# A change to a kernel

A Trainium2 kernel in raw Bass. Each change is traced through the code before it is run; then its result is given, and at the end why.

## The inputs

From the reference program:

~~~python
D_MODEL = 1024
BATCH = 1
SEQ = 512
DEPTH = 1
RET_HEADS = 8
RET_DK = 64
RET_DV = 128
RET_CHUNK = 128
DIFF_HEADS = 8
DIFF_DK = 64
DIFF_DV = 2 * DIFF_DK
Q_BLOCK = 128
EPS = 1e-6
RET_QK = RET_HEADS * RET_DK
RET_V = RET_HEADS * RET_DV
DIFF_QK = DIFF_HEADS * 2 * DIFF_DK
DIFF_V = DIFF_HEADS * DIFF_DV
IN_SPLITS = (RET_QK, RET_QK, RET_V, RET_V, DIFF_QK, DIFF_QK, DIFF_V, DIFF_V, D_MODEL, D_MODEL)
N_IN = 2 * RET_QK + 2 * RET_V + 2 * DIFF_QK + 2 * DIFF_V + 2 * D_MODEL
D_MIX = D_MODEL
A_HEAD_DIM = 64
A_HEADS = (D_MIX // 2) // A_HEAD_DIM
A_WIDTH = A_HEADS * A_HEAD_DIM
DILATED_PATTERNS = ((128, 1), (512, 4), (2048, 16))
BLOCK = 128
B_HEADS = 8
QK_NOPE_DIM = 64
QK_ROPE_DIM = 32
V_HEAD_DIM = (D_MIX - A_WIDTH) // B_HEADS
B_WIDTH = B_HEADS * V_HEAD_DIM
Q_LORA_RANK = 256
KV_LORA_RANK = 128
ROPE_THETA = 10000.0
REL_BUCKETS = 32
REL_MAX_DISTANCE = 2048
IN_COLS = sum(IN_SPLITS_2)
_drawn_inputs = setup_inputs
def setup_inputs(seed=0):
    out = dict(first_inputs(seed))
    for name, value in second_inputs(seed + 1).items():
        if name != "x":
            out[name + "_2"] = value
    return out
def setup_inputs(seed=0):
    import zlib
    import numpy as np
    out = dict(_drawn_inputs(seed))
    spreads = {}
    factors = {'norm_g': 3.206,
     'ret_norm_g': 8.0,
     'diff_q_norm_g': 8.0,
     'diff_k_norm_g': 8.0,
     'diff_lq1': 200.0,
     'diff_lk1': 53.648,
     'diff_lq2': 8.0,
     'diff_lk2': 8.0,
     'diff_sub_norm_g': 8.0,
     'rel_bias_2': 8.0,
     'norm_gain_2': 6.105,
     'a_q_gain_2': 8.0,
     'a_k_gain_2': 8.0,
     'q_c_gain_2': 8.0,
     'kv_c_gain_2': 8.0,
     'qn_gain_2': 8.0,
     'qr_gain_2': 8.0,
     'kn_gain_2': 8.0,
     'kr_gain_2': 8.0}
    for name, (base, spread) in spreads.items():
        noise = np.random.default_rng([zlib.crc32(name.encode()), seed]).standard_normal(out[name].shape)
        drawn = base * np.exp(spread * noise) if base else spread * noise
        out[name] = __import__('jax').numpy.asarray(drawn.astype(out[name].dtype))
    for name, factor in factors.items():
        out[name] = (out[name] * factor).astype(out[name].dtype)
    return out
~~~

## The kernel

This version passes the check below. Parts that the changes do not touch are left out, as marked.

~~~python
from contextlib import ExitStack
import numpy as np
import concourse.bass as bass
from concourse import mybir
F32 = mybir.dt.float32
F32R = mybir.dt.float32r
I32 = mybir.dt.int32
ALU = mybir.AluOpType
ACT = mybir.ActivationFunctionType
AX = mybir.AxisListType
P = 128
S = 512
D = 1024
# ... lines 14 to 17 left out
RH, RDK, RDV = 8, 64, 128
H, DK, DV = 8, 64, 128
N_IN = 9216
A_W = 512
QL, KVL, ROPE, NOPE = 256, 128, 32, 64
IN2 = 4 * A_W + QL + KVL + ROPE + A_W
LAM_INIT = 0.8 - 0.6
MLA_K = NOPE + ROPE
RAW_SLOTS, CHUNK = 2, 2
SPLIT_SLOTS = 4
NCOL = 44
# ... lines 29 to 55 left out
NG = len(GROUPS)
NK = [g[3] for g in GROUPS]
SLAB0 = [sum(NK[:i]) for i in range(NG)]
GROUP_OF = [g for g in range(NG) for _ in range(NK[g])]
CHUNKS = [(g, k, min(CHUNK, NK[g] - k)) for g in range(NG) for k in range(0, NK[g], CHUNK)]
CHUNK_OF = [c for c, (_, _, n) in enumerate(CHUNKS) for _ in range(n)]
CHUNK_START = [SLAB0[g] + k for g, k, _ in CHUNKS]
# ... lines 63 to 67 left out
G_QD, G_DIFF, G_DIFF0, G_DIFF1 = 10, 13, 13, 19
HEAD_NORM = {10: 0, 11: 1024, 14: 512, 15: 1536, 25: 0, 26: 512}
TURNED = {G_RET_OUT: 8, G_DIFF_OUT: 16}
TURN0 = {g: KD * i for i, g in enumerate(TURNED)}
# ... lines 72 to 86 stand in the diff
    n = s - RET_SLAB
    return divmod(n, 4) if 0 <= n < RET_STEPS else (None, None)
def in_diff(g):
    return G_DIFF0 <= g <= G_DIFF1
HEAD_STEPS = 3 * (4 * H + 2) + 1
HEADS_FIRST = 23
def heads_slot_of(g, k):
    return TT * (SLAB0[g] + k - SLAB0[G_VALUES])
# ... lines 95 to 156 left out
def build(nc, a):
    with ExitStack() as ctx:
        def sb(name, shape, dt, scope=ctx):
            return scope.enter_context(nc.sbuf_tensor(name, shape, dt))
        def sem(name):
            return ctx.enter_context(nc.semaphore(name))
        with ExitStack() as scope:
            ret_f = sb("ret_f", [P, 2, 2, S], F32, scope)
            st_f = sb("st_f", [P, 2, 3, P], F32, scope)
            kd_f = sb("kd_f", [P, 2, 3, P], F32, scope)
        x_sb = sb("x_sb", [P, TT, D], F32)
        hT_hi = sb("hT_hi", [P, KD, S], F32R)
        hT_lo = sb("hT_lo", [P, KD, S], F32R)
# ... lines 170 to 173 left out
        with ExitStack() as scope:
            z_sb = sb("z_sb", [P, TT, 3072], F32, scope)
        with ExitStack() as scope:
            oT_hi = sb("oT_hi", [P, KD, S], F32R, scope)
            oT_lo = sb("oT_lo", [P, KD, S], F32R, scope)
            sg_sb = sb("sg_sb", [P, KD, S], F32, scope)
        with ExitStack() as scope:
            sb("o_place", [P, 2 * KD, S], F32R, scope)
            m_hi = sb("m_hi", [P, KD // 2, S], F32R, scope)
            m_lo = sb("m_lo", [P, KD // 2, S], F32R, scope)
        with ExitStack() as scope:
            z_ret = sb("z_ret", [P, TT, 2048], F32, scope)
        sb("z_place", [P, TT, 3072], F32)
# ... lines 187 to 196 stand in the diff
            cT_hi = sb("cT_hi", [P, 3, S], F32R, scope)
            cT_lo = sb("cT_lo", [P, 3, S], F32R, scope)
            rms_row = sb("rms_row", [P, S], F32, scope)
        with ExitStack() as scope:
            prob = sb("prob", [P, 2, 2, S], F32, scope)
        sb("c_place", [P, 7, S], F32)
        pT = sb("pT", [P, 2, 2, S], F32)
        bias = sb("bias", [P, 3, S], F32)
        dist = sb("dist", [P, S], F32)
# ... lines 206 to 208 left out
        cols = sb("cols", [P, NCOL], F32)
        small = sb("small", [P, 36], F32)
        rope_g = sb("rope_g", [P, 2, ROPE], F32)
        lam_v = sb("lam_v", [P, 4, DK], F32)
# ... lines 213 to 236 left out
        rms_dram = nc.dram_tensor("rms_dram", [2, S], F32)
        Z = [ctx.enter_context(nc.psum_tensor(f"Z{i}", [P, 512], F32)) for i in range(4)]
        A = [ctx.enter_context(nc.psum_tensor(f"A{i}", [P, 512], F32)) for i in range(4)]
        kdec_c, qdec_c, chunk_c, freq_c = small[:, 0:8], small[:, 8:16], small[:, 16:20], small[:, 20:36]
        rms_ready, rms_out, rms_in_row = sem("rms_ready"), sem("rms_out"), sem("rms_in_row")
        mix_tanh, m_high, m_low = sem("mix_tanh"), sem("m_high"), sem("m_low")
        x2_high, x2_low, x2_square, x2_sum, x2_mm = (sem(n) for n in ("x2_high", "x2_low", "x2_square", "x2_sum", "x2_mm"))
        pair_out, pair_gated, pair_hi, pair_lo = sem("pair_out"), sem("pair_gated"), sem("pair_hi"), sem("pair_lo")
        h_turned, h_qk, h_mm, h_max, h_exp = sem("h_turned"), sem("h_qk"), sem("h_mm"), sem("h_max"), sem("h_exp")
        h_inv, h_pt, h_pt_out, h_o = sem("h_inv"), sem("h_pt"), sem("h_pt_out"), sem("h_o")
        row_spread, row_turned, row_evicted, pair_first = (sem(n) for n in ("row_spread", "row_turned", "row_evicted", "pair_first"))
        w_first, x_hi, x_lo = sem("w_first"), sem("x_hi"), sem("x_lo")
        x_loaded = [sem(f"x_loaded{t}") for t in range(TT)]
        xt_loaded = [sem(f"xt_loaded{i}") for i in range(5)]
        q_scaled = sem("q_scaled")
        g_loaded, c_loaded, d_loaded, warm = sem("g_loaded"), sem("c_loaded"), sem("d_loaded"), sem("warm")
        x_again, causal_in, row_out = sem("x_again"), sem("causal_in"), sem("row_out")
        dil_in = [sem(f"dil_in{i}") for i in range(4)]
        out_done = sem("out_done")
        raw_ready = [sem("raw_ready0"), sem("raw_ready1")]
        hi_ready, lo_ready, slab_used, z_ready = sem("hi_ready"), sem("lo_ready"), sem("slab_used"), sem("z_ready")
        z_by_act, z_by_dve, th_ready, th_used = sem("z_by_act"), sem("z_by_dve"), sem("th_ready"), sem("th_used")
        t_ready, t_hi, t_lo = sem("t_ready"), sem("t_hi"), sem("t_lo")
        sq_ready, sq_used, src_ready = sem("sq_ready"), sem("sq_used"), sem("src_ready")
        acc_ready = sem("acc_ready")
        cols_ready, lam_dots, lam_exps, lam_ready = sem("cols_ready"), sem("lam_dots"), sem("lam_exps"), sem("lam_ready")
        row_mm, row_ready, o_normed = sem("row_mm"), sem("row_ready"), sem("o_normed")
        gated, head_normed = sem("gated"), sem("head_normed")
# ... lines 265 to 271 stand in the diff
        p_t, p_out, o_mm, o_out = sem("p_t"), sem("p_out"), sem("o_mm"), sem("o_out")
        lat_square, lat_summed = sem("lat_square"), sem("lat_summed")
        trig_in, trig, latent = sem("trig_in"), sem("trig"), sem("latent")
        dve_chain, pool_chain = sem("dve_chain"), sem("pool_chain")
# ... lines 276 to 282 left out
        def slab_freed(eng, s):
            g = GROUP_OF[s]
            if s == SLAB0[g] + NK[g] - 1:
# ... lines 286 to 290 left out
            return sgd_sb if g > G_DIFF else sg_sb
        def block_of(g, t):
            return GROUPS[g][5] // P + t
        def mixed(k):
# ... lines 295 to 300 stand in the diff
        sin_k = lam_v[:, 0, :].rearrange("p (t f) -> p t f", t=TT)
        cos_k = lam_v[:, 1, :].rearrange("p (t f) -> p t f", t=TT)
        sin_q, cos_q = ([gateT[:, 2, 128 * j + 64 * i:128 * j + 64 * (i + 1)].rearrange("p (t f) -> p t f", t=TT)
                         for i in range(2)] for j in range(2))
        q4 = z_sb[:, :, Z_QLAT:Z_QLAT + 768].rearrange("p t (h e) -> p t h e", h=H)
        def turn_gain(g, k):
            return cols[:, TURNED[g] + k:TURNED[g] + k + 1]
# ... lines 308 to 314 left out
        def head_rows(p, j):
            return slice(DK * j, DK * (j + 1)) if p < H // 2 else slice(0, MLA_K)
# ... lines 317 to 332 left out
        def row_bank(p):
            return A[3] if p < H - 1 else A[0]
        def score_columns(i, shared):
            c0 = P if shared and i == 1 else 0
            return slice(c0, c0 + P * (i + 1))
        def head_bias(slot):
            return bias[:, slot, :] if slot < 3 else gateT[:, 7, :]
# ... lines 340 to 347 left out
        def _(sp):
            def chunk(c):
                g, k, n = CHUNKS[c]
                name, col, width = GROUPS[g][0:3]
                if c >= RAW_SLOTS:
                    sp.wait_ge(lo_ready, CHUNK_START[c - RAW_SLOTS] + CHUNKS[c - RAW_SLOTS][2])
                src = a[name][P * k:P * (k + n), col:col + width].rearrange("(s p) c -> p s c", p=P)
                sp.dma_start(raw[:, c % RAW_SLOTS, 0:n, 0:width], src).then_inc(raw_ready[c % RAW_SLOTS], 16)
            def x_turned(k, n):
                src = a["xT"][P * k:P * (k + n), :].rearrange("(s p) c -> p s c", p=P)
# ... lines 358 to 363 stand in the diff
            x_turned(1, 1)
            chunk(1)
            x_turned(2, 2)
# ... lines 367 to 370 left out
            for t in range(TT):
                sp.dma_start(x_sb[:, t, :], a["x"][0, P * t:P * (t + 1), :]).then_inc(x_loaded[t], 16)
            chunk(4)
            sp.dma_start(ident[:, :], a["c_ident"]).then_inc(c_loaded, 16)
            sp.dma_start(small[:, :], a["c_small"]).then_inc(c_loaded, 16)
            sp.dma_start(onehot, a["c_onehot"]).then_inc(d_loaded, 16)
            sp.dma_start(logc, a["c_logc"]).then_inc(d_loaded, 16)
            sp.dma_start(rel_b[:, :], a["rel_bias_2"]).then_inc(d_loaded, 16)
            sp.dma_start(decay[:, :, :], a["c_decay"].rearrange("p (h n) -> p h n", h=RH)).then_inc(d_loaded, 16)
            sp.dma_start(dist[:, :], a["c_alibi"]).then_inc(d_loaded, 16)
            sp.dma_start(rope_g[:, :, :], a["rope_gains"].to_broadcast([P, 2, ROPE])).then_inc(d_loaded, 16)
            sp.dma_start(lam_v[:, :, :], a["lam_vectors"].to_broadcast([P, 4, DK])).then_inc(d_loaded, 16)
            sp.dma_start(pos_i[:, :], a["positions"]).then_inc(d_loaded, 16)
            for c in range(5, len(CHUNKS)):
                g, k, n = CHUNKS[c]
                if g == G_LAM and k == 6:
# ... lines 387 to 392 stand in the diff
                    for i in range(TT):
                        src = a["xT"][2 * P * i:2 * P * (i + 1), :].rearrange("(s p) c -> p s c", p=P)
                        sp.dma_start(x2T[:, 2 * i:2 * i + 2, :], src).then_inc(x_again, 16)
                if g == G_LAYER2 and k == 0:
                    sp.wait_ge(bias_r, H)
                    sp.dma_start(dist[:, :], a["c_causal"]).then_inc(causal_in, 16)
                for p, at in enumerate(((G_LAYER2 + 1, 4), (G_LAYER2 + 1, 4), (G_GATES, 4), (G_GATES + 1, 0))):
                    if (g, k) == at:
                        if p < 2:
                            sp.wait_ge(s_max, 8 * H)
                            sp.wait_ge(x2_sum, 1)
                        else:
                            sp.wait_ge(h_max, 8 * (p - 1))
                        for j in range(2):
                            v = bias_dram[2 * p + j, 0:S]
                            shifted = bass.AP(tensor=v.tensor, offset=640 * (2 * p + j), ap=[[1, P], [1, S]])
                            slot = 2 * (p % 2) + j
                            sp.dma_start(head_bias(slot), shifted).then_inc(dil_in[slot], 16)
                chunk(c)
            for i in range(2):
                for t in range(TT):
                    sp.wait_ge(z_by_dve, dve_evacs[NG - 2 + i] + t + 1)
                    kb = block_of(NG - 2 + i, t)
                    sp.dma_start(a["out"][P * kb:P * (kb + 1), :], x2T[:, kb, :]).then_inc(out_done, 16)
            sp.wait_ge(out_done, 16 * 2 * TT)
        @block.scalar
        def _(act):
# ... lines 420 to 431 left out
            def take(g, t):
# ... lines 433 to 435 left out
                if kind == "queryT":
                    act.copy(qT[:, t, :], Z[t][:, :]).then_inc(z_by_act, 1)
                elif kind == "copy":
# ... lines 439 to 442 left out
                    elif NORMED_INPUT[g]:
                        layer = int(g >= G_LAYER2)
                        act.wait_ge(rms_ready, layer + 1)
                        act.activation((z_ret if g < G_RET else z_sb)[:, t, arg:arg + width], Z[t][:, 0:width], ACT.Copy,
                                       scale=rms[:, layer, 0, t:t + 1]).then_inc(z_by_act, 1)
# ... lines 448 to 451 left out
                elif kind == "gate_d":
# ... lines 453 to 458 left out
                    act.activation(tmp[:, t % 2, :], Z[t][:, :], ACT.Tanh,
                                   scale=rms[:, 0, 1, t:t + 1]).then_inc(gd_tanh, 1)
                elif kind in ("gate", "gateT"):
                    if kind == "gateT":
# ... lines 463 to 465 left out
                        act.activation(tmp[:, t % 2, :], gateT[:, arg // P + t, :], ACT.Tanh,
                                       scale=0.5).then_inc(th_ready, 1)
                    else:
                        if count["th"] >= TT:
                            act.wait_ge(th_used, count["th"] - TT + 1)
                        act.activation(gate_th[:, t, :], Z[t][:, :], ACT.Tanh,
                                       scale=rms[:, 0, 1, t:t + 1]).then_inc(th_ready, 1)
                    count["th"] += 1
            def turned(dst, gain):
                act.wait_ge(t_ready, count["t"] + 1)
                act.activation(dst, A[count["t"] % 4][:, :], ACT.Copy, scale=gain).then_inc(t_hi, 1)
                count["t"] += 1
            def x_high(k):
                act.wait_ge(xt_loaded[XT_DMA[k]], 16)
                act.activation(hT_hi[:, k, :], xT[:, k, :], ACT.Copy, scale=cols_in[:, k:k + 1]).then_inc(x_hi, 1)
# ... lines 481 to 489 left out
            def rms_read(layer):
                act.wait_ge(rms_out, 16 * (layer + 1))
                row = rms_dram[layer:layer + 1, :]
                act.dma_start(rms_row[:, :], row.to_broadcast([P, S])).then_inc(rms_in_row, 16)
            def mix_row(g, t):
                act.wait_ge(z_by_dve, dve_evacs[g] + t + 1)
                th = tanh_of(g)[:, block_of(g, t), :]
                act.activation(th, th, ACT.Tanh, scale=0.5).then_inc(mix_tanh, 1)
            def mixed_high(k):
                act.wait_ge(gated, k + 1)
                act.activation(mixed(k)[0], mT[:, k, :], ACT.Copy, scale=0.5).then_inc(m_high, 1)
            def input_high(k):
                g, t = G_OUT + k // TT, k % TT
                act.wait_ge(z_by_dve, dve_evacs[g] + t + 1)
                act.activation(hT_hi[:, k, :], x2T[:, k, :], ACT.Copy, scale=cols[:, 24 + k:25 + k]).then_inc(x2_high, 1)
# ... lines 505 to 508 left out
            def compressed_squares(t):
# ... lines 510 to 512 left out
                for i, (c0, c1) in enumerate(((0, 256), (256, 384), (384, 416))):
                    act.activation(scratch[:, c0:c1], z_sb[:, t, Z_CQ + c0:Z_CQ + c1], ACT.Square,
                                   accum_out=acc[:, 8 + 4 * i + t:9 + 4 * i + t]).then_inc(acc_ready, 1)
            def latent_square(q):
# ... lines 517 to 519 left out
                elif q == 0:
# ... lines 521 to 526 left out
                else:
                    t, half = divmod(i, 2)
                    src = z_sb[:, t, Z_QLAT + 384 * half:Z_QLAT + 384 * (half + 1)]
                    dst = tmp[:, q % 2, 0:384]
                act.activation(dst, src, ACT.Square).then_inc(lat_square, 1)
            def retention(s):
                r, step = ret_step_of(s)
                if step == 0 and r < RH // 2:
                    act.wait_ge(r_t, r + 1)
                    act.activation(kT[:, r % 2, :], A[2][:, :], ACT.Copy, scale=RDK ** -0.5).then_inc(r_turned, 1)
                if step == 2 and r:
                    act.wait_ge(c_loaded, 32)
                    for hh in range(2):
                        h = 2 * (r - 1) + hh
                        act.wait_ge(r_i, h + 1)
                        act.activation(o_sb[:, :, RDV * h:RDV * (h + 1)],
# ... lines 543 to 555 stand in the diff
                    h, i = divmod(n, 4)
                    if n < N:
                        for j in range(2):
                            act.wait_ge(s_max, 2 * n + j + 1)
                            p = diff_probs(j, n, P * (i + 1))
# ... lines 561 to 568 stand in the diff
                        act.wait_ge(o_mm, 4 * hd + 4)
                        for t in range(TT):
                            c = 32 + H * t + hd
                            act.activation(prob[:, 1, 0, P * t:P * (t + 1)], A[3][:, DV * t:DV * (t + 1)], ACT.Square,
                                           accum_out=stat[:, c:c + 1]).then_inc(o_squared, 1)
                    yield
            def heads_turned(p, c):
                K, slot = (P, head_slot(p, 0)) if p < H // 2 else (MLA_K, head_slot(p, c // 2))
                gain = cols[0:K, 37 + c:38 + c] if p < H // 2 else cols[0:K, 39 + c % 2:40 + c % 2]
                bank = A[3] if turn_number(p, c) == 1 else A[2]
                act.wait_ge(h_turned, turn_number(p, c) + 1)
                act.activation((kT if c % 2 else qT)[0:K, slot, :], bank[0:K, :], ACT.Copy, scale=gain).then_inc(h_qk, 1)
            def heads():
# ... lines 582 to 598 left out
                def exps(n, j):
                    w = P * (n % 4 + 1)
                    act.wait_ge(h_max, 2 * n + j + 1)
                    act.activation(probs[:, n % 4, j, 0:w], probs[:, n % 4, j, 0:w], ACT.Exp, bias=nmax[:, j, n:n + 1],
                                   scale=-1.0, accum_out=rsum[:, n, j:j + 1]).then_inc(h_exp, 1)
# ... lines 604 to 655 left out
            act.dma_start(cols_in[:, :], a["cols"]).then_inc(g_loaded, 16)
# ... lines 657 to 737 left out
        def _(pool):
# ... lines 739 to 744 left out
            def lo(s):
# ... lines 746 to 748 left out
                pool.tensor_tensor(w_lo[:, s % SPLIT_SLOTS, 0:width],
                                   raw[:, c % RAW_SLOTS, s - CHUNK_START[c], 0:width],
                                   w_hi[:, s % SPLIT_SLOTS, 0:width], ALU.subtract).then_inc(lo_ready, 1)
# ... lines 752 to 783 left out
            def latent_queries(step):
# ... lines 785 to 788 left out
                half = ROPE // 2
                t1, t2 = rope[:, :, :, 0:half], rope[:, :, :, half:ROPE]
                a1, a2 = (gateT[:, i, :].rearrange("p (t h f) -> p t h f", t=TT, h=H) for i in range(2))
                (sin1, sin2), (cos1, cos2) = ([v.unsqueeze(2).broadcast_to([P, TT, H, half]) for v in vs]
# ... lines 793 to 801 left out
                out, x, y, op = ((a1, t1, sin1, ALU.mult), (a2, t2, sin2, ALU.mult), (t1, t1, cos1, ALU.mult),
                                 (t2, t2, cos2, ALU.mult), (t1, t1, a2, ALU.subtract), (t2, t2, a1, ALU.add))[step - 2 * TT]
# ... lines 804 to 808 left out
            def diff_bias(h):
# ... lines 810 to 813 left out
                pool.tensor_scalar(bias[:, h % 2, :], dist[:, :], 2.0 ** -h, 0.5, ALU.mult,
                                   ALU.mult).then_inc(bias_r, 1)
            def diff():
                N = 4 * H
                for n in range(N + 4):
                    h, i = divmod(n, 4)
                    if 1 <= n < N + 1:
                        m = n - 1
                        pool.wait_ge(s_inv, m + 1)
# ... lines 823 to 829 stand in the diff
                    yield
            def heads():
                N = 4 * H
                def gate(n):
# ... lines 834 to 843 left out
                def low(n):
                    if n in SPLIT_STEP:
# ... lines 846 to 848 left out
                        pool.tensor_tensor(lo_, o_raw(p), hi_, ALU.subtract).then_inc(pair_lo, 1)
# ... lines 850 to 859 left out
            def heads_slot(g, k, steps):
                v = heads_slot_of(g, k)
                lo(SLAB0[g] + k + 3)
# ... lines 863 to 867 left out
            def diff_slot(g, k, steps):
                v = TT * (KD * (g - G_DIFF0) + k)
                lo(SLAB0[g] + k + 3)
                if g == G_DIFF0 and k == 1:
                    diff_bias(0)
                for half in range(2):
                    if normed_in(g) and k < 2:
                        c0, t = HEAD_NORM[g - 1], 2 * k + half
                        pool.wait_ge(z_by_act, act_evacs[g - 1] + t + 1)
                        square(z_sb[:, t, c0:c0 + 512], 512, squares_d)
                    for _ in range(diff_due(v + 2 * half + 1) - diff_due(v + 2 * half - 1)):
# ... lines 879 to 902 left out
        def _(dve):
# ... lines 904 to 937 left out
            def turned(dst_lo, dst_hi, gain):
                dve.wait_ge(t_hi, count["t"] + 1)
                dve.scalar_tensor_tensor(dst_lo, A[count["t"] % 4][:, :], gain, dst_hi,
                                         ALU.mult, ALU.subtract).then_inc(t_lo, 1)
                count["t"] += 1
            def x_low(k):
                dve.wait_ge(x_hi, k + 1)
                dve.scalar_tensor_tensor(hT_lo[:, k, :], xT[:, k, :], cols_in[:, k:k + 1], hT_hi[:, k, :],
                                         ALU.mult, ALU.subtract).then_inc(x_lo, 1)
            def row_rms(layer):
                if layer:
                    dve.wait_ge(x2_mm, 1)
                    sums, scale = A[3][:, 0:TT], 2.0 / D
                else:
                    dve.wait_ge(acc_ready, TT)
                    sums, scale = acc[:, 0:TT], 1.0 / D
# ... lines 954 to 957 left out
            def queries_scaled():
                dve.wait_ge(z_by_act, act_evacs[1])
                dve.wait_ge(rms_in_row, 16)
                for p in range(RH // 2):
                    dve.tensor_tensor(qT[:, p, :], qT[:, p, :], rms_row[:, :], ALU.mult).then_inc(q_scaled, 1)
            def mixed_low(k):
                dve.wait_ge(m_high, k + 1)
                hi_, lo_ = mixed(k)
                dve.scalar_tensor_tensor(lo_, mT[:, k, :], 0.5, hi_, ALU.mult, ALU.subtract).then_inc(m_low, 1)
            def input_low(k):
                dve.wait_ge(x2_high, k + 1)
                dve.scalar_tensor_tensor(hT_lo[:, k, :], x2T[:, k, :], cols[:, 24 + k:25 + k], hT_hi[:, k, :],
                                         ALU.mult, ALU.subtract).then_inc(x2_low, 1)
# ... lines 971 to 1136 left out
            def diff():
                N = 4 * H
                for n in range(N + 4):
# ... lines 1140 to 1143 left out
                    if n < N:
                        w = P * (i + 1)
                        if i == 0:
                            dve.wait_ge(bias_r, h + 1)
                        if n >= 4:
                            dve.wait_ge(p_t, n - 3)
                        for j in range(2):
                            dve.wait_ge(s_mm, 2 * max(n, n // 4 * 4 + 1) + j + 1)
                            dve.tensor_tensor_reduce(diff_probs(j, n, w), A[j][:, score_columns(i, True)],
                                                     bias[:, h % 2, S - w:S], -1.0, TOP, ALU.add, ALU.min,
                                                     nmax[:, j, n:n + 1]).then_inc(s_max, 1)
                    if 0 <= n - LAG < N:
# ... lines 1156 to 1160 left out
                        dve.tensor_copy(pT[:, 0, m % 2, 0:wm], A[2][:, 0:wm]).then_inc(p_out, 1)
                    if i == 3 and n >= 7:
                        hd = h - 1
                        dve.wait_ge(o_squared, TT * (hd + 1))
                        if hd % (H // 2) == 0:
                            dve.wait_ge(z_by_dve, dve_evacs[(G_DIFF0 + 4 if hd else G_DIFF0) + 1])
                        o = o_sb[:, :, DV * hd:DV * (hd + 1)]
                        dve.tensor_tensor(o, A[3][:, :].rearrange("p (t e) -> p t e", t=TT), o,
                                          ALU.mult).then_inc(o_out, 1)
                    if 1 <= n < N + 1:
                        m = n - 1
                        wm = P * (m % 4 + 1)
                        dve.wait_ge(s_scaled, m + 1)
                        p0 = diff_probs(0, m, wm)
# ... lines 1175 to 1185 stand in the diff
                    for _ in range(diff_due(v + t) - diff_due(v + t - 1)):
                        next(steps)
                    if normed_in(g) and k in (3, 4):
                        next(norms[g])
                    if g == G_DIFF0 + 4 and k in (5, 6):
# ... lines 1191 to 1197 left out
            def heads():
                N = 4 * H
                def scores(n, j):
                    p, i = divmod(n, 4)
                    w = P * (i + 1)
                    slot = 2 * (p % 2) + j
                    if i == 0 and p < H // 2:
                        dve.wait_ge(dil_in[slot], 16 * (p // 2 + 1))
                    if n == 4 * (H // 2) and j == 0:
                        dve.wait_ge(causal_in, 16)
                    b = head_bias(slot)[:, w - 1::-1] if p < H // 2 else dist[:, S - w:S]
# ... lines 1209 to 1211 left out
                    dve.tensor_tensor_reduce(probs[:, n % 4, j, 0:w], A[j][:, score_columns(i, p < H // 2)], b, -1.0, TOP,
                                             ALU.add, ALU.min, nmax[:, j, n:n + 1]).then_inc(h_max, 1)
                def turned_probs(m, j):
# ... lines 1215 to 1219 left out
                    dve.tensor_copy(turned_place(m, j),
                                    A[2][:, 0:P * (i + 1)].rearrange("p (b s) -> p b s", s=P)).then_inc(h_pt_out, 1)
                def pair_end(p):
# ... lines 1223 to 1225 left out
                    dve.scalar_tensor_tensor(o_raw(p), A[3][:, :], 0.5, o_raw(p), ALU.mult, ALU.mult).then_inc(pair_out, 1)
# ... lines 1227 to 1265 left out
            def rotate(view, heads, cos, sin, scr):
                half = ROPE // 2
# ... lines 1268 to 1413 left out
        def _(pe):
# ... lines 1415 to 1427 left out
            def retention(s):
# ... lines 1429 to 1439 left out
                if step == 1:
                    if r < RH // 2:
# ... lines 1442 to 1447 left out
                        for c in range(TT):
                            cc = slice(P * c, P * (c + 1))
                            for hh in range(2):
                                rows = slice(RDK * hh, RDK * (hh + 1))
                                last = pe.matmul(A[hh][:, cc], kT[rows, r % 2, cc], qT[rows, r, cc],
# ... lines 1453 to 1455 left out
                    if r:
# ... lines 1457 to 1459 left out
                        for c in range(1, TT):
                            cc = slice(P * c, P * (c + 1))
                            for hh in range(2):
                                rows = slice(RDK * hh, RDK * (hh + 1))
                                pe.matmul(A[2 + hh][:, cc], qT[rows, p, cc], st_f[rows, p % 2, c - 1, :],
                                          start=c == 1, stop=False, skip_group_check=True)
                if step == 2 and r:
                    pe.wait_ge(z_by_act, act_evacs[3 + p // 2])
                    for hh in range(2):
                        pe.wait_ge(r_pf, 2 * p + hh + 1)
                        for c in range(TT):
                            cc = slice(P * c, P * (c + 1))
                            v0 = 1024 + 256 * p + P * hh
                            last = pe.matmul(A[2 + hh][:, cc], ret_f[:, p % 2, hh, cc], z_ret[:, c, v0:v0 + P],
                                             start=False, stop=c == TT - 1, skip_group_check=True)
                        last.then_inc(r_i, 1)
                if step == 3 and r < RH // 2:
# ... lines 1477 to 1480 left out
                    for c in range(3):
                        for hh in range(2):
                            v0 = 1024 + 256 * r + P * hh
                            last = pe.matmul(A[3][RDK * hh:RDK * (hh + 1), P * c:P * (c + 1)],
                                             kd_f[:, r % 2, c, RDK * hh:RDK * (hh + 1)], z_ret[:, c, v0:v0 + P],
                                             start=True, stop=True)
# ... lines 1487 to 1494 stand in the diff
                    last = pe.transpose(diff_qk_bank(w, i)[:, P * t:P * (t + 1)], z_sb[:, t, c0:c0 + P], ident[:, :])
                last.then_inc(qk_t, 1)
            def diff():
# ... lines 1498 to 1511 stand in the diff
                    if im == 0 and hm:
                        pe.wait_ge(o_out, hm)
                    if im == 0 and hm % (H // 2) == 0:
                        pe.wait_ge(z_by_act, act_evacs[G_DIFF0 + 4 if hm else G_DIFF0])
                    for kb in range(im + 1):
                        kk = slice(P * kb, P * (kb + 1))
                        last = pe.matmul(A[3][:, DV * im:DV * (im + 1)], pT[:, 0, m % 2, kk], diff_values(hm)[:, kb, :],
                                         start=kb == 0, stop=kb == im)
                    last.then_inc(o_mm, 1)
                def turn_probs(m):
                    pe.wait_ge(s_comb, m + 1)
# ... lines 1523 to 1530 stand in the diff
                    last.then_inc(p_t, 1)
                pe.wait_ge(lam_ready, 1)
                scores(0)
                for n in range(N + 4):
                    h, i = divmod(n, 4)
                    if 0 <= n - LAG < N:
                        turn_probs(n - LAG)
# ... lines 1538 to 1545 stand in the diff
                    if 0 <= n - 3 < N and i == 3:
                        outputs(n - 3)
                    yield
            last_turn = []
            def heads_turn(p, c):
# ... lines 1551 to 1557 left out
                K = P if p < H // 2 else MLA_K
                bank = A[3] if turn_number(p, c) == 1 else A[2]
                for t in range(TT):
                    last = pe.transpose(bank[0:K, P * t:P * (t + 1)], src[:, t, :], ident[:, :])
                last.then_inc(h_turned, 1)
                last_turn.append((h_qk, turn_number(p, c) + 1))
            def heads():
                N = 4 * H
                def scores(n, js):
# ... lines 1567 to 1571 left out
                    for i in (0, 1) if shared and n % 4 == 0 else (n % 4,):
                        for j in js:
                            rows, slot = head_rows(p, j), head_slot(p, j)
                            pe.matmul(A[j][:, score_columns(i, shared)], qT[rows, slot, P * i:P * (i + 1)],
                                      kT[rows, slot, 0:P * (i + 1)], start=True, stop=True).then_inc(h_mm, 1)
                def turn_probs(m, j):
# ... lines 1578 to 1580 left out
                    for kb in range(m % 4 + 1):
                        kk = slice(P * kb, P * (kb + 1))
                        last = pe.transpose(A[2][:, kk], probs[:, m % 4, j, kk], ident[:, :])
                    last.then_inc(h_pt, 1)
                    last_turn.append((h_pt_out, 2 * m + j + 1))
                def turn_row(p):
# ... lines 1587 to 1589 left out
                    elif p:
                        pe.wait_ge(pair_out, p)
                    for i in range(4):
                        cc = slice(P * i, P * (i + 1))
# ... lines 1594 to 1638 left out
            def turn_when_ready(g, k):
                half = k // 4
                if k % 4 == 0:
                    if g == G_RET_OUT:
                        pe.wait_ge(r_xe, RH)
                        pe.wait_ge(th_used, 4 * (half + 1))
                    else:
                        pe.wait_ge(o_normed, 4 * (half + 3))
# ... lines 1647 to 1746 left out
def kernel(**inputs):
# ... lines 1748 to 1754 left out
    cols = np.concatenate([
# ... lines 1756 to 1775 left out
~~~

## The check

Each version is built for the chip and then run in the instruction-level simulator with its race detector on. The run must end, and the outputs must be finite and agree with the reference within bounds. A version can fail by a data race, a semaphore race, a deadlock, NaN or inf, wrong values, a read of memory that it has not written, or a refusal by the build. The simulator fills memory that was never written with NaN and refuses most reads of bytes that still belong to an earlier tile.

## Change 1, to the kernel above

~~~diff
--- before.py
+++ after.py
@@ -72,15 +72,20 @@
 TURN_LAT = KD * len(TURNED)
 XT_DMA = [0, 1, 2, 2, 3, 3, 4, 4]
 WARM = 4
-DIFF_FIRST, DIFF_SECOND, DIFF_THIRD, DIFF_LAST = 10, 116, 160, 208
+DIFF_FIRST, DIFF_SECOND, DIFF_THIRD, DIFF_LAST = 16, 116, 130, 208
 def diff_due(v):
     if v < DIFF_FIRST:
         return 0
     if v < DIFF_SECOND:
-        return 36 * (v - DIFF_FIRST + 1) // (DIFF_SECOND - DIFF_FIRST)
+        return 34 * (v - DIFF_FIRST + 1) // (DIFF_SECOND - DIFF_FIRST)
     if v < DIFF_THIRD:
-        return 36 + 22 * (v - DIFF_SECOND + 1) // (DIFF_THIRD - DIFF_SECOND)
-    return min(86, 58 + 28 * (v - DIFF_THIRD + 1) // (DIFF_LAST - DIFF_THIRD))
+        return 34 + 5 * (v - DIFF_SECOND + 1) // (DIFF_THIRD - DIFF_SECOND)
+    return min(86, 39 + 47 * (v - DIFF_THIRD + 1) // (DIFF_LAST - DIFF_THIRD))
+def keys_first(w):
+    return w % 4 != 0
+def turn_count(w, i):
+    return 2 * w + 1 + (1 - i if keys_first(w) else i)
+KEYS_SPREAD = {8: 0, 12: 1, 20: 2, 28: 3, 36: 4, 40: 5, 44: 6, 48: 7}
 RET_SLAB = SLAB0[G_RET0]
 RET_STEPS = 4 * (RH // 2 + 1)
 def ret_step_of(s):
@@ -187,10 +192,16 @@
         with ExitStack() as scope:
             decay = sb("decay", [P, RH, P], F32, scope)
         m_sb = sb("m_sb", [P, TT, D], F32)
+        with ExitStack() as scope:
+            keys_once = sb("keys_once", [P, 2, S], F32R, scope)
+            sb("sgd_middle", [P, 2, S], F32, scope)
+            q_stack = sb("q_stack", [P, 4, S], F32R, scope)
         sgd_sb = sb("sgd_sb", [P, KD, S], F32)
         xT = sgd_sb[:, :, :]
         mT, x2T, gateT = (v[:, :, :].rearrange("p t d -> p (t d)").rearrange("p (k s) -> p k s", k=KD)
                           for v in (m_sb, x_sb, o_sb))
+        with ExitStack() as scope:
+            k_stack = sb("k_stack", [P, 4, 2, S], F32R, scope)
         qT = sb("qT", [P, 4, S], F32)
         kT = sb("kT", [P, 4, S], F32)
         with ExitStack() as scope:
@@ -265,7 +276,8 @@
         r_t, r_turned, r_s, r_u, r_i = (sem(n) for n in ("r_t", "r_turned", "r_s", "r_u", "r_i"))
         r_kf, r_pf, r_sf = sem("r_kf"), sem("r_pf"), sem("r_sf")
         r_xe, q_latent = sem("r_xe"), sem("q_latent")
-        qk_t, qk_out, bias_r = sem("qk_t"), sem("qk_out"), sem("bias_r")
+        qk_t, bias_r = sem("qk_t"), sem("bias_r")
+        q_hi, q_lo, k_hi, k_lo, k_in = sem("q_hi"), sem("q_lo"), sem("k_hi"), sem("k_lo"), sem("k_in")
         s_mm, s_max, s_exp, s_comb = sem("s_mm"), sem("s_max"), sem("s_exp"), sem("s_comb")
         s_inv, s_scaled = sem("s_inv"), sem("s_scaled")
         gd_tanh, o_squared = sem("gd_tanh"), sem("o_squared")
@@ -295,6 +307,9 @@
             return (m_hi[:, k, :], m_lo[:, k, :]) if k < KD // 2 else (oT_hi[:, k - KD // 2, :], oT_lo[:, k - KD // 2, :])
         def diff_qk_bank(w, i):
             return A[2] if w else A[2 + i]
+        def stack_slot(w, j):
+            return 2 * (w % 2) + j
+        halves = (slice(0, DK), slice(DK, P))
         def diff_probs(j, n, w):
             return x_sb[:, n % 4, 512 * j:512 * j + w]
         LATENT_SQUARES = [("q", i) for i in range(2 * TT)] + [("k", t) for t in range(TT)]
@@ -358,6 +373,13 @@
                 sp.dma_start(xT[:, k:k + n, :], src).then_inc(xt_loaded[XT_DMA[k]], 16)
             def first_slab(k):
                 sp.dma_start(raw[:, 0, k, :], a["w_in"][P * k:P * (k + 1), 0:512]).then_inc(raw_ready[0] if k else w_first, 16)
+            def keys_spread(w):
+                sp.wait_ge(k_lo, w + 1)
+                if w >= 2:
+                    sp.wait_ge(s_mm, 8 * (w - 1))
+                for j in range(2):
+                    for half in halves:
+                        sp.dma_start(k_stack[half, stack_slot(w, j), :, :].bitcast(F32), keys_once[halves[j], :, :].bitcast(F32)).then_inc(k_in, 16)
             x_turned(0, 1)
             first_slab(0)
             first_slab(1)
@@ -387,6 +409,8 @@
                     sp.wait_ge(row_ready, 1)
                     sp.dma_start(bias_dram[:, :], bias_row).then_inc(row_out, 16)
                     sp.wait_ge(row_out, 16)
+                if SLAB0[g] + k - SLAB0[G_DIFF0] in KEYS_SPREAD:
+                    keys_spread(KEYS_SPREAD[SLAB0[g] + k - SLAB0[G_DIFF0]])
                 if g == G_DIFF_OUT + 1 and k == 0:
                     sp.wait_ge(p_t, 4 * H)
                     sp.wait_ge(s_comb, 4 * H)
@@ -543,13 +567,18 @@
                                        A[2 + hh][:, :].rearrange("p (t e) -> p t e", t=TT), ACT.Copy,
                                        scale=qdec_c[:, h:h + 1]).then_inc(r_xe, 1)
             def diff_queries(w):
-                act.wait_ge(qk_t, 2 * w + 1)
-                act.activation(qT[:, w % 2, :], diff_qk_bank(w, 0)[:, :], ACT.Copy,
-                               scale=cols[:, 35:36]).then_inc(qk_out, 1)
+                act.wait_ge(qk_t, turn_count(w, 0))
+                if w >= 2:
+                    act.wait_ge(s_mm, 8 * (w - 1))
+                for j, half in enumerate(halves):
+                    act.activation(q_stack[half, stack_slot(w, j), :], diff_qk_bank(w, 0)[half, :], ACT.Copy,
+                                   scale=cols[half, 35:36]).then_inc(q_hi, 1)
             def diff_keys(w):
-                act.wait_ge(qk_t, 2 * w + 2)
-                act.activation(kT[:, w % 2, :], diff_qk_bank(w, 1)[:, :], ACT.Copy,
-                               scale=cols[:, 36:37]).then_inc(qk_out, 1)
+                act.wait_ge(qk_t, turn_count(w, 1))
+                if w:
+                    act.wait_ge(k_in, 64 * w)
+                act.activation(keys_once[:, 0, :], diff_qk_bank(w, 1)[:, :], ACT.Copy,
+                               scale=cols[:, 36:37]).then_inc(k_hi, 1)
             def diff():
                 N = 4 * H
                 for n in range(N + 4):
@@ -561,8 +590,8 @@
                             act.activation(p, p, ACT.Exp, bias=nmax[:, j, n:n + 1], scale=-1.0,
                                            accum_out=rsum[:, n, j:j + 1]).then_inc(s_exp, 1)
                     yield
-                    if i in (1, 2) and h + 1 < H:
-                        (diff_queries if i == 1 else diff_keys)(h + 1)
+                    if i in (0, 1) and h + 1 < H:
+                        (diff_keys if keys_first(h + 1) == (i == 0) else diff_queries)(h + 1)
                         yield
                     if i == 2 and n >= 6:
                         hd = (n - 6) // 4
@@ -823,7 +852,7 @@
                         p1 = diff_probs(1, m, P * (m % 4 + 1))
                         pool.tensor_scalar(p1, p1, rinv[:, m, 1:2], lam[:, 0:1], ALU.mult, ALU.mult).then_inc(s_scaled, 1)
                     yield
-                    if i in (1, 2) and h + 1 < H:
+                    if i in (0, 1) and h + 1 < H:
                         yield
                     if i == 2 and h + 1 < H:
                         diff_bias(h + 1)
@@ -1175,11 +1204,26 @@
                         dve.scalar_tensor_tensor(p0, p0, rinv[:, m, 0:1], diff_probs(1, m, wm), ALU.mult,
                                                  ALU.add).then_inc(s_comb, 1)
                     yield
-                    if i in (1, 2) and h + 1 < H:
+                    if i in (0, 1) and h + 1 < H:
                         yield
-                    yield
+                        (keys_low if keys_first(h + 1) == (i == 0) else queries_low)(h + 1)
+                    yield
+            def queries_low(w):
+                for j, half in enumerate(halves):
+                    dve.wait_ge(q_hi, 2 * w + j + 1)
+                    slot = stack_slot(w, j)
+                    dve.scalar_tensor_tensor(q_stack[halves[1 - j], slot, :], diff_qk_bank(w, 0)[half, :],
+                                             cols[half, 35:36], q_stack[half, slot, :], ALU.mult,
+                                             ALU.subtract).then_inc(q_lo, 1)
+            def keys_low(w):
+                dve.wait_ge(k_hi, w + 1)
+                dve.scalar_tensor_tensor(keys_once[:, 1, :], diff_qk_bank(w, 1)[:, :], cols[:, 36:37], keys_once[:, 0, :],
+                                         ALU.mult, ALU.subtract).then_inc(k_lo, 1)
             def diff_slot(g, k, steps, norms):
                 v = TT * (KD * (g - G_DIFF0) + k)
+                if g == G_DIFF0 and k == 1:
+                    queries_low(0)
+                    keys_low(0)
                 for t in range(TT):
                     if normed_in(g) and 2 <= TT * k + t <= 8 and t % 2 == 0:
                         head_sums(2 * k + t // 2 - 1, squares_d)
@@ -1487,8 +1531,11 @@
                     last.then_inc(r_u, 1)
             def diff_turn(w, i):
                 c0 = 1024 * i + P * w
-                if 4 * w - 4 + i > 0:
-                    pe.wait_ge(p_out, 4 * w - 4 + i)
+                at = turn_count(w, i) - turn_count(w, 0 if w % 4 == 0 else 1)
+                if 4 * w - 5 + at > 0:
+                    pe.wait_ge(p_out, 4 * w - 5 + at)
+                elif at and w:
+                    pe.wait_ge(k_lo, 2)
                 if w == H // 2:
                     pe.wait_ge(head_normed, 12 + 4 * i)
                 for t in range(TT):
@@ -1498,14 +1545,18 @@
                 N = 4 * H
                 def scores(n):
                     h = n // 4
-                    pe.wait_ge(qk_out, 2 * h + 2)
+                    if n % 4 == 0:
+                        pe.wait_ge(q_lo, 2 * h + 2)
+                        pe.wait_ge(k_in, 64 * (h + 1))
                     if n:
                         pe.wait_ge(s_max, 2 * n)
                     for i in (0, 1) if n % 4 == 0 else (n % 4,):
                         for j in range(2):
-                            rows = slice(DK * j, DK * (j + 1))
-                            pe.matmul(A[j][:, score_columns(i, True)], qT[rows, h % 2, P * i:P * (i + 1)],
-                                      kT[rows, h % 2, 0:P * (i + 1)], start=True, stop=True).then_inc(s_mm, 1)
+                            bank, keys = A[j][:, score_columns(i, True)], slice(0, P * (i + 1))
+                            slot = stack_slot(h, j)
+                            q = q_stack[:, slot, P * i:P * (i + 1)]
+                            pe.matmul(bank, q, k_stack[:, slot, 0, keys], start=True, stop=False)
+                            pe.matmul(bank, q, k_stack[:, slot, 1, keys], start=False, stop=True).then_inc(s_mm, 1)
                 def outputs(m):
                     hm, im = divmod(m, 4)
                     pe.wait_ge(p_out, m + 1)
@@ -1523,8 +1574,11 @@
                     if m:
                         pe.wait_ge(p_out, m)
                     job, mi = divmod(m + 1, 4)
-                    if mi in (1, 2) and job + 1 < H:
-                        pe.wait_ge(qk_out, 2 * job + 2 + mi)
+                    if mi in (0, 1) and 0 < job + 1 < H:
+                        if keys_first(job + 1) == (mi == 0):
+                            pe.wait_ge(k_lo, job + 2)
+                        else:
+                            pe.wait_ge(q_lo, 2 * job + 4)
                     for kb in range(m % 4 + 1):
                         kk = slice(P * kb, P * (kb + 1))
                         last = pe.transpose(A[2][:, kk], diff_probs(0, m, S)[:, kk], ident[:, :])
@@ -1538,8 +1592,8 @@
                     if 0 <= n - 3 < N and i != 3:
                         outputs(n - 3)
                     yield
-                    if i in (1, 2) and h + 1 < H:
-                        diff_turn(h + 1, i - 1)
+                    if i in (0, 1) and h + 1 < H:
+                        diff_turn(h + 1, 1 - i if keys_first(h + 1) else i)
                         yield
                     if n + 1 < N and i != 0:
                         scores(n + 1)
~~~

### Trace

1. The diff in order.
- `diff_due`: new constants. `turn_count`, `keys_first`, `KEYS_SPREAD` are added.
- Placement: `keys_once`, `sgd_middle`, `q_stack` go under `sgd_sb`; `k_stack` goes under `qT` and `kT`.
- Semaphores: `qk_out` is replaced by `q_hi`, `q_lo`, `k_hi`, `k_lo`, `k_in`.
- SP: `keys_spread`, four DMAs per head.
- ACT: `diff_queries` and `diff_keys` write the high parts, at i = 0, 1 instead of 1, 2.
- Pool: only the yield position.
- DVE: `queries_low`, `keys_low`.
- PE: `diff_turn` waits, `scores` with two accumulating matmuls, `turn_probs` waits, the turn position.

2. Placement. `keys_once` 2S, `sgd_middle` 2S and `q_stack` 4S total 8S, equal to `sgd_sb` [P, KD, S]. `k_stack` is 4·2·S·4 = 16384 bytes; `qT` plus `kT` is 8192 + 8192. Nothing grows.

3. Steps per head. DVE yields twice per n, plus once for i in (0, 1) with h+1 < H: 36·2 + 14 = 86, equal to the cap in `diff_due`. The old count with (1, 2) was also 14. The pieces of `diff_due` meet: v=115 gives 34, v=129 gives 39, v=207 gives 86. Closed.

4. Score layout. For j=0, `q_stack[0:64]` holds high and 64:128 holds low; for j=1 the halves swap. `keys_spread` copies `keys_once[halves[j]]` into both halves of `stack_slot(w, j)`. A K=128 matmul against part 0 gives (hi+lo)·k_hi, and against part 1 (hi+lo)·k_lo. The sum is the complete q·k. Slots are 0, 1 for even w and 2, 3 for odd w.

5. Accumulation. The pair is `start=True, stop=False` and then `start=False, stop=True` on the same columns, back to back. At n%4 == 0, i=1's start clears the bits of the whole bank, as the Trainium skill's PSUM page says, but i=0's group in that bank is complete and its data stays. DVE waits `s_mm` ≥ 2·max(n, 4h+1)+j+1, which is 3 and 4 at n=0: both column pieces are then in. Because `scores(n+1)` is skipped at i=0, `s_mm` gains 4+2+2 = 8 per head; only the second matmul of each pair increments. The counts hold.

6. Does `k_in` mix increments of different heads? Each spread adds 4·16 = 64. Spread w is issued after `k_lo` ≥ w+1; that needs `k_hi` w+1, which ACT issues only after `k_in` ≥ 64w. So all DMAs of w−1 have landed before those of w start, and every wait is for a full total. The DMA page's warning about a shared semaphore does not bite. The same wait protects `keys_once` from being overwritten while read: DVE's part 1 follows `k_hi`.

7. Reuse of stack slots. Spread w≥2 waits `s_mm` ≥ 8(w−1): heads 0..w−2 scored, and w−2 is the last user of the slot. ACT's queries wait on the same count; DVE's low half follows `q_hi`. Example w=7: 48, heads 0..5. Closed.

8. A[2] sharing. `turn_probs` expects `k_lo` or `q_lo` at m+1 = n, so LAG is 2. For w=1: keys turn at n=0 with at=0, 4−5 = −1, no wait; A[2]'s previous readers are queries 0, closed by `scores(0)` waiting `q_lo` ≥ 2. At n=1 at=1: 4−5+1 = 0, so the elif waits `k_lo` ≥ 2, the keys just turned. At n=2 `turn_probs(0)`: job 0, mi 1, waits `q_lo` ≥ 4. Middle w=4: `keys_first` false, queries at n=12 wait `p_out` ≥ 11, the copy of m=10. Then `turn_probs(11)`: job 3, mi 0, waits `q_lo` ≥ 10 = 2·(4+1). Keys at n=13 wait `p_out` ≥ 12. Last w=7: keys at n=24 wait 23; `turn_probs(23)` waits `k_lo` ≥ 8. At job=7, `job + 1 < H` fails and no turn exists. Counts agree.

9. `qk_t` order. ACT waits `turn_count(1,1)` = 3 for keys and 4 for queries; for w=4, 9 for queries and 10 for keys. PE's `1 - i if keys_first` passes i=1 first for w=1. ACT and DVE use the same test. For w=0 it is 1 then 2, like the old order.

10. Does the SP queue deadlock, since a spread blocks weight loads? Loads may run to the chunk whose predecessor waited for chunk c−3's low parts, and `lo` runs 3 slabs ahead, so slab s's spread is reachable near slot s−8. w=1 at slab 12: keys are made near step 2, v≈21, slot 5; scores(4) comes near step 10, slot 11. w=4 at slab 36: keys at step 35, v=118, slot 29; scores(16) near step 40, slot 32 to 33. w=7 at slab 48: keys near step 62, v≈168, slot 42, after spread 6, reachable at slot 36; chunk 48's low part is due at slot 45. scores(28) comes near v=177. Each spread is issued before both its use and the stall of the loads. `KEYS_SPREAD` keys are even, so they are chunk starts.

11. Cycle inside a step. PE n: `turn_probs(n-2)`, turn, later scores. DVE n: `p_out`, then the low part; ACT: exps, then high. DVE's low part needs ACT's high, which needs PE's turn, which needs `p_out` already issued earlier on DVE. No cycle. For w=0, DVE waits at slot 1; where PE and ACT call the w=0 turns is left out.

12. Normed inputs of head 4. Queries wait `head_normed` ≥ 12, keys ≥ 16. The group-15 norms run at k=3, 4 of group 16, v 108 to 115; the keys turn comes at v=118. That closes.

13. Who else uses the borrowed bytes? `sgd_sb` first holds `xT`. Its last DVE read feeds `hT_lo`, whose PE use precedes the turns on PE, and ACT follows `qk_t`. `qT`/`kT` retention reads are PE matmuls before turn 0, completing in order, then `qk_t`, `k_lo`, SP. Later `sgd_sb` takes gates. The printed indices make 14 to 16 the second inputs (values awaited by `act_evacs[G_DIFF0 + 4]`) and 17 the gate, so groups 18 and 19 appear to be its writers. The last scores, n=31, run near step 76, v≈190, and DVE has waited their `s_mm` and so, through PE, `k_in` 512. The margin is narrow, but the order is on DVE's own queue; the evacuation lines are left out.

14. Legality. `queries_low` reads PSUM, `cols` and `q_stack` at one start partition and writes at the other half; its SBUF inputs share a quadrant, so the vector hang condition is not met. One PSUM tensor input. The DMAs are bitcast to F32 on both sides, so no cast is asked of an SP queue, which the DMA page would forbid for a float32r destination. Source [64, 2, S] matches destination [64, 2, S], with partitions in dim 0. Whether the builder insists that a float32r matmul operand be produced as float32r is not something the Trainium skill says; the bits are those already rounded by ACT and DVE.

15. Forecast: no fault follows from the printed lines. The riskiest new access is the spread DMA reading `keys_once` and filling `k_stack`; `act.wait_ge(k_in, 64 * w)` and `sp.wait_ge(s_mm, 8 * (w - 1))` close it. Remaining doubt lies in the producer dtype of `k_stack` and the hidden users of `sgd_sb`. A pass is expected.

Verdict before the run: it passes the check (chance of passing: 77 in 100).

### Result

The version passed the check. It also gave the right result on a Trainium2 chip.

## Why change 1 passed

A near version failed with a data race:

~~~text
PsumBankConflict: PSUM bank conflict (core 0): PE WRITE(A2) and the earlier Activation READ(A2) both use PSUM bank 6, partitions 0-31, and nothing orders them: the earlier instruction is Activation instruction #201 and engine PE is only synchronized with Activation instructions through #197.
Prior Instruction I-983 : ACT Activation wait:S[k_in]>=64 out=[dt.float32r@keys_once_set:[[1024, 128], [1, 512]]] in=[dt.float32@A2_set:[[512, 128], [1, 512]], 0, dt.float32@cols_set+36:[[44, 128], [1, 1]], 0] func=ActivationFunctionType.Copy  update:S[k_hi]++1
[cut]
~~~

From that version to this one:

~~~diff
--- before.py
+++ after.py
@@ -1535,4 +1535,6 @@
                 if 4 * w - 5 + at > 0:
                     pe.wait_ge(p_out, 4 * w - 5 + at)
+                elif at and w:
+                    pe.wait_ge(k_lo, 2)
                 if w == H // 2:
                     pe.wait_ge(head_normed, 12 + 4 * i)
~~~

Bank A[2] is where it could most easily have broken. For w ≥ 1, `diff_qk_bank` puts both the turned keys and the turned queries in A[2], and PE must not write it while ACT or DVE still reads the previous turn.

For w=1 the keys turn first (n=0, `at` = 0) and the queries next (n=1, `at` = 1). Then `4 * w - 5 + at` is 0, so no `p_out` wait exists. `elif at and w: pe.wait_ge(k_lo, 2)` fills the gap. DVE's `keys_low(1)` waits `k_hi` ≥ 2 before its own read of A[2] and then raises `k_lo` to 2, so the wait covers both readers.

The near version lacks only those two lines. Its message names a PE write of A2 against instruction I-983, whose `k_in>=64` wait and `k_hi` update identify `diff_keys(1)`. The message does not print the PE instruction, but the added wait acts on one turn only, the w=1 query turn (`at` = 1, `4 * w - 5 + at` = 0).

From w=2 on, `turn_probs(4*w-5)` waits `k_lo` or `q_lo`, and the second turn waits for that copy through `p_out`.

The rule, stated by the message and the Trainium skill's PSUM page, is that two engines on one bank and quadrant must be ordered. This version also gave the right result on the chip. The near version on a chip: not run.

The trace in hindsight. The forecast was right. Step 8 decided it: it reached 4−5+1 = 0 and the `k_lo` ≥ 2 wait, the line whose removal fails, though the last step named the spread DMA as the riskiest access.

Step 8's "`m+1` = n, so LAG is 2" holds if n is read as the step of the turn: the next `turn_probs(m)` then runs one step later, at m+2. Its later counts use that correctly.

Step 10 puts `scores(28)` "near v=177"; if PE steps like DVE, it is step 70, v = 181, which leaves more room.

Steps 10 and 13 rest on left-out pacing and evacuation lines, and step 13 guesses the groups' roles. Step 13 also has DVE past the `s_mm` wait of n=31 by v≈190, but that wait stands in DVE's step 77, which `diff_due` first reaches at v = 193, so the margin it claims does not follow from the printed lines. The pass settles the doubts over the producer dtype of `k_stack` and later users of `sgd_sb` for this version.

To carry over. When two results take turns in one PSUM bank and the guard is a count that starts only once a pipeline has filled, compute it for the first trips; where it gives zero or less, find another wait that covers every reader of the previous contents.
